# A change to a kernel

A Trainium2 kernel in raw Bass. Each change is traced through the code before it is run; then its result is given, and at the end why.

## The inputs

From the reference program:

~~~python
D_MODEL = 1024
BATCH = 1
SEQ = 512
DEPTH = 2
DEC_BATCH = 1
DEC_SEQ = 256
PAST_LEN = 128
GRID_W = 64
N_BRANCH = 3
BRANCH_WIDTH = D_MODEL // 2
ROPE_THETA = 10000.0
EPS = 1e-6
NEG = -1e30
A_QK_DIM = 64
A_V_DIM = 2 * A_QK_DIM
A_HEADS = BRANCH_WIDTH // A_V_DIM
A_QK_WIDTH = 2 * A_HEADS * A_QK_DIM
Q_BLOCK = 128
B_HEAD_DIM = 64
B_HEADS = BRANCH_WIDTH // B_HEAD_DIM
NA_KH = 8
NA_KW = 16
C_GROUPS = ((128, 1), (512, 4), (2048, 16))
C_HEAD_DIM = 128
C_HEADS_PER_GROUP = BRANCH_WIDTH // C_HEAD_DIM
C_HEADS = len(C_GROUPS) * C_HEADS_PER_GROUP
C_QKV_WIDTH = C_HEADS * C_HEAD_DIM
C_QBLOCK = 64
COL_A_Q = 0
COL_A_K = COL_A_Q + A_QK_WIDTH
COL_A_V = COL_A_K + A_QK_WIDTH
COL_B_Q = COL_A_V + BRANCH_WIDTH
COL_B_K = COL_B_Q + BRANCH_WIDTH
COL_B_V = COL_B_K + BRANCH_WIDTH
COL_C_Q = COL_B_V + BRANCH_WIDTH
COL_C_K = COL_C_Q + C_QKV_WIDTH
COL_C_V = COL_C_K + C_QKV_WIDTH
COL_Z = COL_C_V + C_QKV_WIDTH
COL_G = COL_Z + N_BRANCH * BRANCH_WIDTH
def setup_inputs(seed: int = 0) -> dict:
    key = jax.random.key(seed)
    ks = jax.random.split(key, 22)
    f32 = jnp.float32
    def nrm(k, shape, s):
        return jax.random.normal(k, shape, f32) * s
    def gain(k, shape):
        return 1.0 + 0.02 * jax.random.normal(k, shape, f32)
    return {
        'x_prompt': nrm(ks[0], (BATCH, SEQ, D_MODEL), 1.0),
        'x_sample': nrm(ks[1], (DEC_BATCH, DEC_SEQ, D_MODEL), 1.0),
        'c_prompt': nrm(ks[2], (BATCH, D_MODEL), 1.0),
        'c_sample': nrm(ks[3], (DEC_BATCH, D_MODEL), 1.0),
        'ln_g': gain(ks[4], (DEPTH, D_MODEL)),
        'w_ada': nrm(ks[5], (DEPTH, D_MODEL, 3 * D_MODEL), D_MODEL ** -0.5),
        'b_ada': nrm(ks[6], (DEPTH, 3 * D_MODEL), 0.02),
        'w_in': nrm(ks[7], (DEPTH, D_MODEL, IN_WIDTH), D_MODEL ** -0.5),
        'qn_a': gain(ks[8], (DEPTH, A_QK_DIM)),
        'kn_a': gain(ks[9], (DEPTH, A_QK_DIM)),
        'lam_q1': nrm(ks[10], (DEPTH, A_QK_DIM), 0.1),
        'lam_k1': nrm(ks[11], (DEPTH, A_QK_DIM), 0.1),
        'lam_q2': nrm(ks[12], (DEPTH, A_QK_DIM), 0.1),
        'lam_k2': nrm(ks[13], (DEPTH, A_QK_DIM), 0.1),
        'subln_a': gain(ks[14], (DEPTH, A_V_DIM)),
        'qn_b': gain(ks[15], (DEPTH, B_HEAD_DIM)),
        'kn_b': gain(ks[16], (DEPTH, B_HEAD_DIM)),
        'rpb_b': nrm(ks[17], (DEPTH, B_HEADS, 2 * NA_KH - 1, 2 * NA_KW - 1), 0.1),
        'qn_c': gain(ks[18], (DEPTH, C_HEAD_DIM)),
        'kn_c': gain(ks[19], (DEPTH, C_HEAD_DIM)),
        'w_br': nrm(ks[20], (DEPTH, N_BRANCH, BRANCH_WIDTH, D_MODEL), BRANCH_WIDTH ** -0.5),
        'w_out': nrm(ks[21], (DEPTH, D_MODEL, D_MODEL), D_MODEL ** -0.5),
    }
def setup_inputs(seed=0):
    import zlib
    import numpy as np
    out = dict(_drawn_inputs(seed))
    spreads = {}
    factors = {'ln_g': 6.128,
     'qn_a': 8.0,
     'kn_a': 8.0,
     'lam_q1': 8.0,
     'lam_k1': 8.0,
     'lam_q2': 16.746,
     'lam_k2': 4.44,
     'subln_a': 8.0,
     'qn_b': 8.0,
     'kn_b': 8.0,
     'rpb_b': 8.0,
     'qn_c': 8.0,
     'kn_c': 8.0}
    for name, (base, spread) in spreads.items():
        noise = np.random.default_rng([zlib.crc32(name.encode()), seed]).standard_normal(out[name].shape)
        drawn = base * np.exp(spread * noise) if base else spread * noise
        out[name] = __import__('jax').numpy.asarray(drawn.astype(out[name].dtype))
    for name, factor in factors.items():
        out[name] = (out[name] * factor).astype(out[name].dtype)
    return out
~~~

## The kernel

This version passes the check below. Parts that the changes do not touch are left out, as marked.

~~~python
from contextlib import ExitStack
import math
import numpy as np
import concourse.bass as bass
from concourse import mybir
F32 = mybir.dt.float32
F32R = mybir.dt.float32r
BF16 = mybir.dt.bfloat16
U16 = mybir.dt.uint16
ALU = mybir.AluOpType
ACT = mybir.ActivationFunctionType
AX = mybir.AxisListType
P = 128
# ... lines 14 to 16 left out
TOK = SEQ + DEC
# ... lines 18 to 20 left out
TILES = TOK // P
# ... lines 22 to 28 left out
HEADS = 4
NG = dict(A=1, B=1, C=3)
SEGS = dict(A=4, B=4, C=2)
# ... lines 32 to 35 left out
ROW_GAIN = dict(A=0, B=256, C=512)
# ... lines 37 to 51 left out
MERGE_ORDER = ("C", "A", "B")
PARKED = ("A", "B")
GROUP_ORDER = (("C", 0), ("zA", 0), ("C", 1), ("zA", 1), ("C", 2), ("zB", 0), ("C", 3),
               ("A", 0), ("A", 1), ("zB", 1), ("A", 2), ("A", 3),
               ("B", 0), ("B", 1), ("B", 2), ("B", 3))
# ... lines 57 to 88 left out
def layer_units(l):
    out, ada = [], [("a", l, e) for e in range(ADA_GROUPS[l])]
    def head(kind, h, g=0, middle=False):
        for t in range(TILES):
# ... lines 93 to 95 left out
    for h in range(HEADS):
        head("A", h, middle=h > 0)
    head("B", 0)
    for h in range(1, HEADS):
        head("B", h, middle=True)
    for h in range(HEADS):
# ... lines 102 to 106 left out
    for kind, j in GROUP_ORDER:
        out.extend(("s", l, kind, j, i) for i in range(len(PRODUCTS)))
        if kind in MERGE_ORDER:
# ... lines 110 to 141 left out
def last_group(g):
    return group_after(g) is None
# ... lines 144 to 149 left out
MOVES = {("B", 3, 0, 4): range(0, 4), ("B", 3, 0, 5): range(4, 7), ("C", 0, 0, 0): range(7, KC + 1)}
def normed_in_order(l):
    if l == 0:
        return [(half, k) for k in range(KC) for half in range(2)]
    return [(half, k) for half in range(2) for k in range(KC)]
def opened(u):
    if u[0] == "q":
        _, l, kind, h, g, t = u
        if g == 0 and kind in "AB" and h > 0:
            return (l, kind, h - 1, t)
        if g == 0 and kind in "BC" and h == 0:
            return (l, "A" if kind == "B" else "B", 3, t)
        if kind == "C" and g == 2 and t >= 3:
            return (l, "C", h, t - 3)
        if kind == "C" and g == 0 and h > 0 and t < 3:
            return (l, "C", h - 1, 3 + t)
    if u[0] == "a":
        n = AT[u] - AT[("q", u[1], "C", 3, 2, 5)]
        if n > 0:
            return (u[1], "C", 3, 2 + n)
    return None
OPENED = [opened(u) for u in UNITS]
ATT = [a for a in OPENED if a is not None]
AT_TILE = {a: n for n, a in enumerate(OPENED)}
ATT_AT = {a: n for n, a in enumerate(ATT)}
assert len(ATT) == len(set(ATT)) == DEPTH * 3 * HEADS * TILES
def narrow(a):
    return a[1] == "C" and a[3] < GROUPS[0][1]
def by_rows(a):
    return a[1] == "A" or narrow(a)
def b_groups(l):
    return [AT[u] for u in ([("q", l, "B", h, 0, t) for h in range(1, HEADS) for t in (1, 3, 5)]
                            + [("q", l, "C", 0, 0, t) for t in (1, 3, 5)] + [("q", l, "C", 0, 1, t) for t in (1, 3)])]
def paired(a):
    return a[1] == "B"
def second(a):
    return paired(a) and a[3] % 2 == 1
def mate(a):
    return (*a[:3], a[3] + 1) if paired(a) and a[3] % 2 == 0 else a
def steps():
    out = [{} for _ in range(6)]
    for n, a in enumerate(OPENED):
        if a is None:
            continue
        at = [n, n + 1, n + 2] * 2
        if paired(a):
            groups, p = b_groups(a[0]), 3 * a[2] + a[3] // 2
            at = groups[p:p + 3] + [g + a[3] % 2 for g in groups[p:p + 3]]
        for d, i in zip(out, at):
            d.setdefault(i, []).append(a)
    return out
SCORED, CROSSED, VALUED, TOPPED, COPIED, TAKEN = steps()
PARK_IN = {(l, "A"): AT_TILE[l, "A", HEADS - 1, TILES - 1] + 3 for l in range(DEPTH)}
PARK_IN.update({a[:2]: n for n, taken in TAKEN.items() for a in taken if a[1:] == ("B", HEADS - 1, TILES - 1)})
SWISHED_IN, KEPT_IN = ({AT[("s", *g, 0)] + d: [(g, m)] for g in SWISHED for d, m in zip(at, BLOCKS)}
                       for at in (SWISH_Y_AT, KEEP_AT))
def turned_events():
    out = []
    for n, u in enumerate(UNITS):
        if n >= 3 and OPENED[n - 3] is not None and by_rows(OPENED[n - 3]):
            out.append(("y", OPENED[n - 3]))
        if n >= 2 and UNITS[n - 2][0] in "qa":
# ... lines 212 to 220 stand in the diff
        return [("q", *u[1:5], half) for half in range(2)]
    if u[0] == "a":
        return [u]
    if u[0] in "sb":
        return []
    return [(*u[:-1], u[-1] // 2)]
FIRST_USE, LAST_USE = {}, {}
for _n, _u in enumerate(UNITS):
    for _p in pieces_of(_u):
        FIRST_USE.setdefault(_p, _n)
        LAST_USE[_p] = _n
PIECES = list(FIRST_USE)
SLOT_OF, BEFORE_IN_SLOT = {}, {}
_held = [None] * RING
BEFORE_GROUPS = {}
for _p in PIECES:
    if _p[0] == "o" and _p[2] == 0:
        BEFORE_GROUPS[_p[1]] = tuple(_held)
        _g = groups_of(_p[1])[-1]
        for _b, _u in enumerate((("s", *_g, 2), ("s", *_g, 5), ("s", *_g, 6), ("b", *_g, 3))):
            _held[_b] = ("group", _p[1], _b)
            LAST_USE[_held[_b]] = AT[_u]
    if _p[0] == "q" and _p[1] > 0 and _p[2:5] == ("A", 0, 0):
        SLOT_OF[_p], BEFORE_IN_SLOT[_p] = RING + _p[5], None
        continue
    _late = _p[0] == "z" and _p[2] == "C" or _p[0] == "a" and _p[2] == ADA_GROUPS[_p[1]] - 1
    _b = min((2, 3) if _late or _p[:4] == ("q", 1, "A", 1) else range(RING), key=lambda b: LAST_USE[_held[b]] if _held[b] else -1)
    SLOT_OF[_p], BEFORE_IN_SLOT[_p], _held[_b] = _b, _held[_b], _p
WIDTH = dict(q=PIECE, z=D, o=D, a=2 * PIECE)
STORED = {p: n for n, p in enumerate(p for p in PIECES if p[0] != "a")}
FIRST_PIECES = [[p for p in PIECES if p[:3] == ("q", l, "A") and p[3] < 2] for l in range(DEPTH)]
BY_NORM = [p for pieces in FIRST_PIECES for p in pieces]
def split_slots():
    out, before = {}, 0
    for n, p in enumerate(PIECES):
        if p in BY_NORM:
            continue
        if p[0] == "a":
            continue
        free = LAST_USE[BEFORE_IN_SLOT[p]] if BEFORE_IN_SLOT[p] else -1
        before = max(before + 1, free + 1, AT[LAYER_UNITS[p[1]][0]] + 8, min(free + 3, FIRST_USE[p] - 3))
        if p[0] == "z" and p[2:] == ("C", 0):
            before = FIRST_USE[p] - 2
        assert free < before < FIRST_USE[p] - 1, (p, free, before, FIRST_USE[p])
        out[before] = p
    return out
SPLIT_IN = split_slots()
LOW_IN = {n + (3 if p[0] == "o" and p[2] in (1, 2) else 1): p for n, p in SPLIT_IN.items()}
assert len(LOW_IN) == len(SPLIT_IN)
SPLIT_ORDER = [p for n in range(len(UNITS)) for p in
               ([SPLIT_IN[n]] if n in SPLIT_IN else
                [q for l, pieces in enumerate(FIRST_PIECES) for q in pieces if AT[LAYER_UNITS[l][0]] == n])]
class Tally:
    def __init__(self, sem, events, unit=1):
        self.sem, self.unit = sem, unit
        self.order = list(events)
        self.value = {e: unit * (n + 1) for n, e in enumerate(self.order)}
        self.told = 0
    def at(self, event):
        return self.sem, self.value[event]
# ... lines 281 to 284 left out
def build(nc, x_in, c_in, w, w_gate, w_branch, w_mod, w_first, rows, cols, ada_first, rpb, ident_in, sum_in, rope_a, rope_c, mask_c, mask_s, mask_b, lam_c, y):
    ctx = ExitStack()
    with ctx:
        place = [16512]
        t_at = {}
        def sb(name, shape, dt=F32, offset=None):
            size = int(np.prod(shape[1:])) * (2 if dt == U16 else 4)
            at = place[0] if offset is None else offset
            t = nc.alloc_sbuf_tensor_at(name, shape, dt, offset=at)
            if offset is None:
# ... lines 295 to 379 left out
        cos_a = sb("rope_a_sb", [P, 2, TILES, 32])
        cos_c = sb("rope_c_sb", [P, 2, TILES, 64])
# ... lines 382 to 416 left out
        ps_pt = pt("ps_pt", 2)
        ps_pv = pt("ps_pv", 1)
        ps_tr = pt("ps_tr", 1)
# ... lines 420 to 423 left out
        def heads_first(u):
            return u in LAYER_UNITS[u[1]][:TILES]
# ... lines 426 to 431 left out
        roped = [u for u in items if u[2] != "B"]
        adas = [u for u in UNITS if u[0] == "a"]
        zs = [u for u in UNITS if u[0] == "z"]
        bias_parts = [(l, h, part) for l in range(DEPTH) for h in range(HEADS) for part in range(4)]
# ... lines 436 to 452 left out
        rel_p_in = tally("rel_p_in", [(l, h) for l in layers for h in range(HEADS)], unit=16 * 2)
        rel_s_in = tally("rel_s_in", [(l, h) for l in layers for h in range(HEADS)], unit=16 * 4)
# ... lines 455 to 494 left out
        turned_t = tally("turned_t", TURNED)
        turned_out = tally("turned_out", TURNED)
        score_ready = tally("score_ready", ATT)
        masked = tally("masked", [a for a in ATT if a[1] != "A"])
        top_ready = tally("top_ready", [a for a in ATT if a[1] != "B"])
# ... lines 500 to 503 left out
        weight_ready = tally("weight_ready", [a for a in ATT if not narrow(a)])
# ... lines 505 to 507 left out
        v_moved = tally("v_moved", [(l, h, t) for l in layers for h in range(HEADS) for t in range(4)], unit=16 * 5)
# ... lines 509 to 512 left out
        y_ready = tally("y_ready", [a for a in ATT if by_rows(a)])
# ... lines 514 to 537 left out
        back_in = [tally(f"back_in{n}", [(l, kind) for l in layers for kind in PARKED], unit=16) for n in range(2)]
        back_hi = tally("back_hi", [(l, kind, k) for l in layers for kind in PARKED for k in range(HK)])
        back_lo = tally("back_lo", [(l, kind, k) for l in layers for kind in PARKED for k in range(HK)])
        def opens_gates(u):
            return u[0] == "z" and u[3] == 0
        def parity(g):
            return GATES.index(g) % 2
        def kept_block(a, g, block_):
            th, ch = block_
            n = len(PARKED) * g[0] + PARKED.index(g[1][1])
            return a[n, :, 2 * g[2] + ch, th * HALF:(th + 1) * HALF]
        def quadrant(a, name):
            half, k0 = {"11": (0, 0), "12": (0, HK), "21": (1, 0), "22": (1, HK)}[name]
            return a[:, k0:k0 + HK, half * HALF:(half + 1) * HALF]
        def mixed(m, part):
            if m == "S4":
                return quadrant((act_hi, act_lo)[part], "21")
            return (mix_hi, mix_lo)[part][MIXES.index(m)][:]
        def moved_in(x, part):
            return quadrant((act_hi, act_lo)[part], x[1:]) if x[0] == "X" else mixed(x, part)
        def sum_bank(u):
            return dict(P=ps_score[:, 0:HALF], R=ps_score[:, 512:512 + HALF], Q=ps_pt[:, 0:HALF])[PRODUCTS[u[4]][0]]
        def group_unit(u):
            return u[1:4]
        def output_unit(l, p):
            f, half = OUTPUTS[p]
            return ("o", l, 2 * f + half)
        def output_place(u):
            return OUTPUTS.index((u[2] // 2, u[2] % 2))
        def squared(l, n):
            return (n // 2, n % 2) if l == 0 else OUTPUTS[n]
        def last_square(l, half):
            return max(n for n in range(2 * KC) if squared(l, n)[1] == half)
        def group_of(t):
            return 0 if t < GROUPS[0][1] else 1
        ROPE = dict(A=(cos_a, 32), C=(cos_c, 64))
        def slot_of(kind, half, k):
            return (k + 1) % KC if half == 0 and kind in "AB" else k
        def move_views(a, spare, n):
            src = a[:, n, 0:SEQ].rearrange("p (x r k) -> p r k x", r=4, k=8) if n < KC else spare
            dst = spare if n == 0 else a[:, n - 1, 0:SEQ]
            return (dst if n == KC else dst.rearrange("p (r k x) -> p r k x", r=4, k=8)), src
        def out_part(k, part):
            return out_early[k][part][:] if k < len(out_early) else (act_hi, act_lo)[part][:, k, :]
        def out_views(k, dst):
            prompt = merged[:, k, 0:SEQ].rearrange("p (r k x) -> p r k x", r=4, k=8)
            return ((dst[:, 0:SEQ].rearrange("p (x r k) -> p r k x", r=4, k=8), prompt),
                    (dst[:, SEQ:TOK], merged[:, k, SEQ:TOK]))
        def bank_of(u):
            return (AT[u] % 2) * 512
        def made(u, c0, c1):
            bank = bank_of(u)
            return dict(proj=ps_proj, score=ps_score, turned=ps_pt)[bank_key(u)[0]][:, bank + c0:bank + c1]
        def tile_of(kind, h, g, part, t):
            if kind == "C" and g == 2:
                return own_v[:, t % 5, :] if part == 2 else own_qk[:, t % 2, part, :]
            if kind == "B" and h >= 2 and part == 2 and t == 0:
                return own_v[:, h - 1, :]
            b = 2 if kind == "C" and g == 1 else h % 2
            return qkv[b][:, part, t * P:(t + 1) * P]
# ... lines 598 to 604 stand in the diff
            return ps_pt[:, 512:1024] if second(a) else ps_pt[:, 0:512]
        def probs_block(a, n):
            if second(a):
                return probs[0][:, 512 * (n // 2) + 256 + n % 2 * P:512 * (n // 2) + 256 + (n % 2 + 1) * P]
            return probs_t[:, n * P:(n + 1) * P]
        def near_blocks(t):
            return (t, t + 1) if t < 3 else (0, 3)
        def bias_part(t):
            return 0 if t < 3 else t - 2
        def blocks(kind, t):
            g0, n, keys = GROUPS[group_of(t)]
            if kind == "A":
                return [(b * P, 0, g0 + b, slice(0, P)) for b in range(n)]
            if kind == "B":
                tiles = near_blocks(t) if t < 4 else (4, 5)
                return [(m * 512 + b * P, 0, vt, slice(64 * m, 64 * m + 64))
                        for m in range(2) for b, vt in enumerate(tiles)]
            return ([(b * P, 0, g0 + b, slice(0, P)) for b in range(2)]
                    + [(256 + (g - 1) * P, g, t, slice(0, P)) for g in (1, 2)])
        def near(n):
            first = AT[LAYER_UNITS[UNITS[n][1]][0]]
            back = [n - i if n - i >= first else None for i in range(4)]
            return (*(None if i is None else OPENED[i] for i in back),
                    *(None if i is None else UNITS[i] for i in back[1:]))
        block = ctx.enter_context(nc.Block())
        @block.sync
        def _(sp):
            rel_base = RPB_ALL - (RPB_PAD + 7 * 31 + 15)
            def load_biases(l, h):
                if h == 0:
                    sp.wait_ge(*xn_ready.at((l, 1, KC - 1)))
                else:
                    sp.wait_ge(*bias_ready.at((l, h - 1, 3)))
                for m in range(2):
                    src = rpb[l, 2 * h + m]
                    sp.dma_start(rel_p[:, m, :], bass.AP(src.tensor, src.offset + (rel_base + 8 - RP),
                                                         [[1, 16], [31, 8], [1, RP]])).then_inc(rel_p_in.sem, 16)
                for m in range(2):
                    src = rpb[l, 2 * h + m]
                    for j in range(2):
                        sp.dma_start(rel_s[64 * j:64 * j + 64, m, :],
                                     bass.AP(src.tensor, src.offset + (rel_base + 2 + j - RS),
                                             [[31, 4], [4, 16], [1, RS]])).then_inc(rel_s_in.sem, 16)
            def move_values(l, h, t):
                sp.wait_ge(*act_read.at(("q", l, "C", h, 0, t)))
                if h == 0:
                    sp.wait_ge(*pv_ready.at((l, "B", 2, 3)))
                dst = qkv[h % 2]
                for j, s, n in ((0, 112, 16), (0, 0, 16), (1, 16, 32), (2, 48, 32), (3, 80, 32)):
                    at = 32 * t + (s + 16) % P % 32
                    sp.dma_start(dst[at:at + n, 2, j * P:(j + 1) * P], v_new[s:s + n, t, :]).then_inc(v_moved.sem, 16)
            def load_first(k):
                if first_slots[k] in first_slots[:k]:
                    sp.wait_ge(*first_done.at(first_slots.index(first_slots[k])))
                sp.dma_start(first_ada[k][:], w_first[k]).then_inc(first_in[k], 16)
            for k in range(KC):
                sp.dma_start(merged[:, k, :], x_in[:, k, :]).then_inc(x_loaded[k], 16)
            for dst, src in ((ada_b, ada_first), (sums, sum_in)):
                sp.dma_start(dst[:], src).then_inc(first_small_in, 16)
# ... lines 664 to 696 left out
            def load_part(g, n):
                if n == 0:
# ... lines 699 to 701 left out
                    sp.wait_ge(*pv_ready.at((g[0], "C", HEADS - 1, TILES - 1)))
# ... lines 703 to 725 left out
            for p in PIECES:
# ... lines 727 to 750 left out
                if p[0] == "q" and p[5] == 0:
                    if p[2] == "B" and p[3] > 1:
                        load_biases(p[1], p[3] - 1)
                    if p[2:5] == ("C", 0, 0):
                        load_biases(p[1], HEADS - 1)
# ... lines 756 to 768 left out
        def _(pool):
# ... lines 770 to 772 left out
            def biases(l, h):
                for part, last in enumerate((2, 3, 4, 5)):
# ... lines 775 to 778 left out
                    if h > 0:
                        pool.wait_ge(*masked.at((l, "B", h - 1, last)))
# ... lines 781 to 798 left out
            for n, u in enumerate(UNITS):
                if u[0] == "q" and u[5] == 5 and (u[2] == "B" or u[2:4] == ("A", 3)) and u[2:4] != ("B", 3):
                    biases(u[1], (u[3] + 1) % HEADS)
        @block.tensor
        def _(pe):
# ... lines 804 to 810 left out
            def claim(u):
                before = BEFORE_IN_BANK[u]
                if bank_key(u)[0] == "score" and u[1] > 0:
                    pe.wait_ge(*ntop_ready.at((u[1] - 1, "C", HEADS - 1, TILES - 1)))
                elif before is None:
# ... lines 816 to 820 left out
            def multiply(u):
# ... lines 822 to 841 left out
                if x[0] == "S" and before is None:
# ... lines 843 to 861 left out
            def first_turn(k):
                pe.wait_ge(*first_copied.at(k))
                for s in range(2):
                    op = pe.matmul(ps_tr[:, 4 * k + 2 * s:4 * k + 2 * s + 2], first_row[:, k % 2, s * P:(s + 1) * P],
# ... lines 866 to 904 left out
                    if l > 0 and k == 2:
                        mean_squares(l, 1)
                if l == 0:
                    pe.wait_ge(consts_in, 16 * 2)
                for u in units:
                    for k in range(KC - APART[l], KC):
                        if u[5] == 0:
                            ready(k)
                        op = one(u, k)
                    op.then_inc(*proj_ready.inc(u))
            late_turns = {4: ((7, 0),), 5: ((4, 1),), 6: ((1, 2), (5, 3)), 7: ((2, 4), (6, 5))}
            late_groups = {6: 6, 7: 4}
            def mean_squares(l, half):
                c0, n = COLS[half]
                pe.wait_ge(*sq_added.at((l, last_square(l, half))))
                pe.matmul(ps_pt[:, half * 512:half * 512 + n], ones[:], sq_sum[half][:], start=True, stop=True
                          ).then_inc(*ms_ready.inc((l, half)))
            def scores(a):
                l, kind, h, t = a
                g0, n, _ = GROUPS[group_of(t)]
                keys = keys_of(kind, t)
                last = ("q", l, kind, h, 2, t) if kind == "C" else ("q", l, kind, h, 0, g0 + n - 1)
                pe.wait_ge(*turned_out.at(("t", last)))
                if (kind, h, t) == ("A", 0, 0):
                    pe.wait_ge(*dve_read.at(("q", l, "A", 0, 0, JOINT - 1)))
                if ATT_AT[a] and not second(a):
                    before = ATT[ATT_AT[a] - 1]
                    pe.wait_ge(*(exp_ready if before[1] == "A" else ntop_ready).at(before))
                if narrow(a):
                    v = qkv[h % 2][:, 1, :]
                    for g in range(3):
                        c0, m = (0, keys) if g == 0 else (keys + (g - 1) * P, P)
                        for i in range(4):
                            k = tile_of("C", h, g, 1, t)
                            if g == 0:
                                k = bass.AP(v.tensor, v.offset + 32 * i,
                                            [v.ap[0], [32 * ((i + 1) % 4 - i), 2], [P, 4], [1, 32]])
                            op = pe.matmul(ps_score[32 * i:32 * i + 32, c0:c0 + m],
                                           tile_of("C", h, g, 0, t)[:, 32 * i:32 * i + 32], k, start=True, stop=True)
                elif kind == "C":
                    for g in range(3):
                        lo, m = (0, keys) if g == 0 else (keys + (g - 1) * P, P)
                        kk = qkv[h % 2][:, 1, g0 * P:g0 * P + keys] if g == 0 else tile_of("C", h, g, 1, t)
                        op = pe.matmul(ps_score[:, lo:lo + m], tile_of("C", h, g, 0, t), kk, start=True, stop=True)
                else:
                    for m in range(2):
                        rows_ = slice(64 * m, 64 * m + 64)
                        q, k = qkv[h % 2][rows_, 0, t * P:(t + 1) * P], qkv[h % 2][rows_, 1, g0 * P:g0 * P + keys]
                        if kind == "B" and t < 4:
                            v = qkv[h % 2][rows_, 1, :]
                            b0, b1 = near_blocks(t)
                            k = bass.AP(v.tensor, v.offset + b0 * P, [v.ap[0], [(b1 - b0) * P, 2], [1, P]])
                        c0 = score_at(a, m)
                        op = pe.matmul(ps_score[:, c0:c0 + keys], q, k, start=True, stop=True)
                op.then_inc(*score_ready.inc(a))
            def turn_probs(a):
                kind, t = a[1], a[3]
                pe.wait_ge(*(exp_ready if narrow(a) else weight_ready).at(a))
                if a[1:] == ("A", 0, 0):
                    pe.wait_ge(*dve_read.at(("q", a[0], "A", 0, 0, TILES - 1)))
                if ATT_AT[a] and not second(a):
                    pe.wait_ge(*pt_act.at(ATT[ATT_AT[a] - 1]))
                for n, (c0, *_rest) in enumerate(blocks(kind, t)):
                    op = pe.transpose(crossed_probs(a)[:, n * P:(n + 1) * P], probs[ATT_AT[a] % 2][:, c0:c0 + P], ident[:])
                op.then_inc(*pt_ready.inc(a))
            def values(a):
                l, kind, h, t = a
                pe.wait_ge(*pt_act.at(a))
                if ATT_AT[a] and not second(a):
                    before = ATT[ATT_AT[a] - 1]
                    pe.wait_ge(*(y_ready if by_rows(before) else y_out).at(before))
                blk = blocks(kind, t)
                if narrow(a):
                    pe.wait_ge(*v_moved.at((l, h, 3)))
                    for n in range(4):
                        _, g, vt, vc = blk[n]
                        for i in range(4):
                            op = pe.matmul(ps_pv[32 * i:32 * i + 32, 0:P],
                                           probs_t[:, n * P + 32 * i:n * P + 32 * i + 32],
                                           tile_of(kind, h, g, 2, (i + n) % 4 if n < 2 else vt),
                                           start=n == 0, stop=n == 3)
                    op.then_inc(*pv_ready.inc(a))
                    return
                if kind == "B":
                    for n in range(2):
                        for m in range(2):
                            _, g, vt, vc = blk[2 * m + n]
                            j = 2 * m + n
                            c0 = P if second(a) else 0
                            op = pe.matmul(ps_pv[vc, c0:c0 + P], tile_of(kind, h, g, 2, vt)[:, vc], probs_block(a, j),
                                           start=n == 0, stop=n == 1)
                else:
                    for n, (_, g, vt, vc) in enumerate(blk):
                        pt, v = probs_t[:, n * P:(n + 1) * P], tile_of(kind, h, g, 2, vt)
                        sta, mov = (pt, v) if kind == "A" else (v, pt)
                        op = pe.matmul(ps_pv[:, 0:P], sta, mov, start=n == 0, stop=n == len(blk) - 1)
                op.then_inc(*pv_ready.inc(a))
            def turn_y(a):
                if TURNED_BEFORE[("y", a)]:
                    pe.wait_ge(*turned_out.at(TURNED_BEFORE[("y", a)]))
                pe.wait_ge(*y_ready.at(a))
                pe.transpose(turned_y(a), y_tok[:], ident[:]).then_inc(*turned_t.inc(("y", a)))
            def turn_unit(u):
                if TURNED_BEFORE[("t", u)]:
                    pe.wait_ge(*turned_out.at(TURNED_BEFORE[("t", u)]))
                if u[0] == "q":
                    pe.wait_ge(*qk_ready.at(u))
                    pe.transpose(ps_tr[:, 0:P], qk[:, 0:P], ident[:])
                    op = pe.transpose(ps_tr[:, P:2 * P], qk[:, P:2 * P], ident[:])
                else:
                    pe.wait_ge(*act_read.at(u))
                    for s in range(3):
                        op = pe.matmul(ps_tr[:, 2 * s:2 * s + 2], mod_row[:, u[2] % 2, s * P:(s + 1) * P], sums[:],
                                       start=True, stop=True)
                op.then_inc(*turned_t.inc(("t", u)))
            pe.wait_ge(ones_set, 3)
            pe.wait_ge(c_ready, 1)
            mean_squares(0, 0)
            first_columns(0)
            mean_squares(0, 1)
            for n, u in enumerate(UNITS):
                l = u[1]
                a0, a1, a2, a3, u1, u2, u3 = near(n)
                at = n - AT[LAYER_UNITS[l][0]]
# ... lines 1029 to 1032 left out
                def between(k):
# ... lines 1034 to 1036 left out
                    if k == late_groups.get(at, 1):
                        for a in SCORED.get(n, ()):
                            scores(a)
                        if a3 is not None and a3[1] == "A":
# ... lines 1041 to 1043 left out
                        if a3 is not None and narrow(a3):
# ... lines 1045 to 1047 left out
                        if u2 is not None and u2[0] in "qa" and at not in late_turns:
                            turn_unit(u2)
# ... lines 1050 to 1120 left out
        def _(act):
# ... lines 1122 to 1149 left out
            def roots(l, half):
                c0, n = COLS[half]
                act.wait_ge(*ms_ready.at((l, half)))
                act.activation(rstd_all[:, c0:c0 + n], ps_pt[:, c0:c0 + n], ACT.Ln,
# ... lines 1154 to 1192 left out
            def move_high(l, n):
                act.wait_ge(*proj_ready.at(("q", l, "B", 3, 0, 3)))
# ... lines 1195 to 1198 left out
            def turn_out(u):
                act.wait_ge(*turned_t.at(("t", u)))
                if u[0] == "q":
                    _, _, kind, h, g, t = u
                    if kind == "C" and g == 2:
                        dst = own_qk[:, t % 2, :, :]
                    else:
                        dst = qkv[2 if kind == "C" and g == 1 else h % 2][:, 0:2, t * P:(t + 1) * P]
                    if kind == "C" and g == 0 and t < 4:
                        v = qkv[h % 2][:, 0, t * P:(t + 1) * P]
                        src = ps_tr[:, 0:256].rearrange("p (a b) -> p a b", a=2)
                        act.activation(bass.AP(v.tensor, v.offset, [v.ap[0], [TOK + 16, 2], [1, 112]]), src[:, :, 0:112],
                                       ACT.Copy)
                        act.activation(bass.AP(v.tensor, v.offset + 112, [v.ap[0], [TOK - 112, 2], [1, 16]]),
                                       src[:, :, 112:P], ACT.Copy).then_inc(*turned_out.inc(("t", u)))
                        return
                    if kind == "B" and t < 4:
                        first, step = (((t - 1) * P + 64, P - 64) if t in (1, 2) else (3 * P, -3 * P) if t == 0
                                       else (2 * P + 64, P))
                        v = qkv[h % 2][:, 0, :]
                        act.activation(bass.AP(v.tensor, v.offset + first, [v.ap[0], [step, 2], [1, 64]]),
                                       ps_tr[:, 0:P].rearrange("p (g j) -> p g j", g=2), ACT.Copy)
                        act.activation(dst[:, 1, :], ps_tr[:, P:2 * P], ACT.Copy).then_inc(*turned_out.inc(("t", u)))
                        return
                    act.activation(dst, ps_tr[:, 0:256].rearrange("p (a b) -> p a b", a=2),
                                   ACT.Copy).then_inc(*turned_out.inc(("t", u)))
                else:
                    if u[2] >= 2:
                        act.wait_ge(*mod_summed.at((*u[:2], u[2] - 2)))
                    act.activation(mod_new[:, u[2] % 2, :], ps_tr[:, 0:6], ACT.Copy).then_inc(*turned_out.inc(("t", u)))
            def turn_out_y(a):
                l, kind, h, t = a
                act.wait_ge(*turned_t.at(("y", a)))
                if kind == "C":
                    may_store(l, "B")
# ... lines 1234 to 1238 left out
                act.activation(dst, src, ACT.Copy,
                               scale=sub_gain[:] if kind == "A" else 1.0).then_inc(*turned_out.inc(("y", a)))
            def may_store(l, kind):
                act.wait_ge(*park_done.at((l, kind)))
            def park(l, kind):
                last = (l, kind, HEADS - 1, TILES - 1)
                if kind == "A":
                    act.wait_ge(*turned_out.at(("y", last)))
# ... lines 1247 to 1249 left out
            def take_y(a):
                l, kind, h, t = a
                act.wait_ge(*pv_ready.at(mate(a)))
                may_store(l, "A" if kind == "B" else "B")
                c1 = P if second(a) else 0
                if kind == "B" and t < 4:
# ... lines 1256 to 1263 left out
            def take(u):
                bank = bank_of(u)
                act.wait_ge(*proj_ready.at(u))
                if u[0] == "q":
# ... lines 1268 to 1279 left out
                    if kind == "B" and h >= 2 and t > 0 or (kind, h, g) == ("C", 0, 0) and t >= 4:
                        act.wait_ge(*pv_ready.at((l, "B", h - 2 if kind == "B" else 2, 3 if t < 4 else 5)))
# ... lines 1282 to 1302 left out
            def copy_probs(a):
# ... lines 1304 to 1310 left out
                else:
                    act.activation(probs_t[:, 0:n], ps_pt[:, 0:n], ACT.Copy).then_inc(*pt_act.inc(a))
# ... lines 1313 to 1401 left out
                act.dma_start(kept_block(yz_kept, g, block_), z_sig[block_][:]).then_inc(*yz_kept_out[block_].inc(g))
            def s_high(g, c):
                i = PLACE[c]
                act.wait_ge(*(combo_ready.at((g, c)) if c in COMBOS else quarter_in[c].at(g)))
                if c == "T4" and group_before(g) is None:
                    act.wait_ge(*proj_ready.at(("z", g[0], "C", 7)))
                act.activation(s_hi[i][:], s_raw[i][:], ACT.Copy).then_inc(*s_hi_ready.inc((g, c)))
            def branch_high(g):
                b = parity(g)
                act.wait_ge(*wb_in[b].at(g))
                act.activation(wb_hi[b][:], wb_raw[b][:], ACT.Copy).then_inc(*wb_hi_ready.inc(g))
            def mix_high(l, m):
                act.wait_ge(*mix_step.at((l, *MIX_PIECES[-1])))
                if m == "S4":
                    act.wait_ge(*proj_ready.at(("z", l, "C", 7)))
                else:
                    act.wait_ge(*pv_ready.at((l, "C", HEADS - 1, TILES - 1)))
                act.activation(mixed(m, 0), mix_raw[:, MIXES.index(m)], ACT.Copy).then_inc(*mix_hi_ready.inc((l, m)))
            def back_high(l, kind, k):
                if k % 2 == 0:
                    act.wait_ge(*back_in[k // 2].at((l, kind)))
                act.activation(yz_hi[:, k, :], y_t[:, k, :], ACT.Copy).then_inc(*back_hi.inc((l, kind, k)))
            def begin_output(l):
                out_high(l, OUT_ORDER[-1])
                if l + 1 < DEPTH:
                    load_lam(l + 1)
                for p in range(3):
                    load_old(l, p)
                act.preload_act_table_set("natural_log_exp_and_others")
                if l + 1 < DEPTH:
                    lambda_exp(l + 1)
            def finish_output(u):
                l, p = u[1], output_place(u)
                f, half = OUTPUTS[p]
                c0, m = COLS[half]
                act.wait_ge(*dve_read.at(u))
                if l + 1 < DEPTH:
                    squares(l + 1, p)
                act.dma_start(y[:, f, c0:c0 + m], merged[:, f, c0:c0 + m]).then_inc(*y_kept[p % 3].inc((l, p)))
                if p + 3 < len(OUTPUTS):
                    load_old(l, p + 3)
            act.dma_start(c_t[:], c_in).then_inc(c_loaded, 16)
            act.preload_act_table_set("natural_log_exp_and_others")
            act.dma_start(lamc[:], lam_c).then_inc(lam_c_in, 16)
            act.wait_ge(c_loaded, 16)
            act.activation(c_silu[:], c_t[:], ACT.Exp, scale=-1.0).then_inc(silu_step, 1)
            for n in range(2 * KC):
                act.wait_ge(x_loaded[n // 2], 16)
                squares(0, n)
            for n, u in enumerate(UNITS):
                l = u[1]
                a0, a1, a2, a3, u1, u2, u3 = near(n)
                if u == LAYER_UNITS[l][0]:
                    norm(l)
                if u == ("q", l, "C", 0, 0, 0):
                    for i in MOVES[u[2:]]:
                        move_high(l, i)
                if u1 is not None and (u1[0] in "qa" or opens_gates(u1)):
                    take(u1)
                if u1 is not None and u1[0] == "q":
# ... lines 1462 to 1469 stand in the diff
                    if a[1] == "A":
                        y_rstds(a)
                    elif not by_rows(a):
# ... lines 1473 to 1478 stand in the diff
                    take(u1)
                for kind in PARKED:
                    if n == PARK_IN[l, kind]:
                        park(l, kind)
                if u1 is not None and u1[0] == "z" and u1[2] == "C":
                    gated_high(u1)
                if u[0] == "z" and u[2] == "C":
                    if u[3] in MIX_HI_AT:
                        mix_high(l, MIX_HI_AT[u[3]])
                    for c in FIRST_HI_AT.get(u[3], ()):
                        s_high(groups_of(l)[0], c)
                for g, m in KEPT_IN.get(n, ()):
                    keep_part(g, m)
                if u1 is not None and u1[0] == "s":
                    if u1[4] < 2:
                        keep(u1)
                    elif u1[4] > 2:
                        sigmoid(u1)
                if u[0] in "sb":
                    g, at = group_unit(u), u[4] + (0 if u[0] == "s" else len(PRODUCTS))
                    if group_before(g) is None:
                        if at == 0:
                            mix_high(l, "S4")
                        if at == 1:
                            s_high(g, "T4")
                        if at == 4:
                            branch_high(g)
                    if g[1] in PARKED and g[2] == 0 and at in (3, 4):
                        for k in (2 * at - 6, 2 * at - 5):
                            back_high(l, g[1], k)
                    if after_swish(g):
                        for c in OWN_HI_AT.get(at, ()):
                            s_high(g, c)
                    if g in GATES and gate_after(g) and at == (2 if group_before(g) else 5):
                        branch_high(gate_after(g))
                    if not last_group(g):
                        for c in (SHORT_HI_AT if g in SWISHED else HI_AT).get(at, ()):
                            s_high(group_after(g), c)
                    else:
                        for k in OUT_HI_AT.get((u[0], u[4]), ()):
                            out_high(l, k)
                if u == ("z", l, "C", 2) and l + 1 < DEPTH:
                    act.wait_ge(*qk_ready.at(("q", l, "C", 3, 2, 5)))
                    act.wait_ge(*mod_summed.at(("a", l, ADA_GROUPS[l] - 1)))
                    load_params(l + 1)
                if u1 is not None and u1[0] == "b" and u[0] == "o":
                    begin_output(l)
                if n in SPLIT_IN:
                    high_part(SPLIT_IN[n])
                if u[0] == "q" and u[2] == "B":
                    for i in MOVES.get(u[2:], ()):
                        move_high(l, i)
                if u1 is not None and u1[0] == "o":
                    finish_output(u1)
                if u[0] == "o" and l + 1 < DEPTH:
                    norm_beside_outputs(l, output_place(u))
                if u == LAYER_UNITS[l][-1]:
                    finish_output(u)
            for p in range(2 * KC - 3, 2 * KC):
                act.wait_ge(*y_kept[p % 3].at((DEPTH - 1, p)))
        @block.vector
        def _(dve):
# ... lines 1541 to 1553 left out
            def prepare_rows(l):
# ... lines 1555 to 1561 left out
                for kind, d in (("A", 64), ("B", 64), ("C", 128)):
# ... lines 1563 to 1587 left out
            def first_gain(k):
# ... lines 1589 to 1592 left out
                dve.tensor_tensor(mod[:, k:k + 9:8, :], ps_tr[:, 4 * k:4 * k + 4].rearrange("p (f g) -> p f g", g=2),
# ... lines 1594 to 1614 left out
                dve.scalar_tensor_tensor(out=normed[:, slot_of("A", half, k), c0:c0 + n],
                                         in0=merged[:, k, c0:c0 + n],
                                         scalar=gain[:, k, half:half + 1], in1=rstd_all[:, c0:c0 + n],
                                         op0=ALU.mult, op1=ALU.mult).then_inc(*xn_ready.inc((l, half, k)))
# ... lines 1619 to 1725 left out
            def tops(a):
# ... lines 1727 to 1741 left out
                elif kind == "B":
# ... lines 1743 to 1764 left out
                if kind != "B":
# ... lines 1766 to 1769 left out
            def divisors(a):
# ... lines 1771 to 1777 left out
                if narrow(a):
                    return
                if kind != "A":
                    for m in range(n):
                        part = probs[i % 2][:, 512 * m:512 * m + keys] if kind == "B" else probs[i % 2][:, 0:keys + 256]
# ... lines 1783 to 1793 left out
            def scale_y(a):
# ... lines 1795 to 1798 left out
                if narrow(a):
# ... lines 1800 to 1807 left out
            def modulate(u):
# ... lines 1809 to 1811 left out
                dve.wait_ge(*turned_out.at(("t", u)))
                dve.tensor_tensor(mod[:].rearrange("p f g -> p (f g)")[:, 2 * s0:2 * s0 + n], mod_new[:, e % 2, 0:n],
                                  col[:, COL_ADA + 2 * s0:COL_ADA + 2 * s0 + n], ALU.add).then_inc(*mod_summed.inc(u))
            def gate(u):
# ... lines 1816 to 1824 left out
                if by_rows(last):
                    dve.wait_ge(*turned_out.at(("y", last)))
# ... lines 1827 to 1841 left out
            def move_low(l, n):
                dve.wait_ge(*proj_ready.at(("q", l, "B", 3, 0, 3)))
# ... lines 1844 to 2012 left out
            for n, u in enumerate(UNITS):
                l = u[1]
                a0, a1, a2, a3, u1, u2, u3 = near(n)
# ... lines 2016 to 2019 left out
                if u == ("q", 0, "B", 0, 0, 0):
# ... lines 2021 to 2024 left out
                if u3 is not None and u3[0] == "a":
# ... lines 2026 to 2028 left out
                first_tops = TILES <= n - AT[LAYER_UNITS[l][0]] <= TILES + 1
                if first_tops and a0 is not None:
                    tops(a0)
                if u1 is not None and u1[0] == "q":
                    item_begin(u1)
                if u1 is not None and u1[0] == "z":
                    gate(u1)
                if u2 is not None and u2[0] == "z" and u2[2] == "C":
                    gated_low(u2)
                if u1 is not None and u1[0] == "s":
                    add_up(u1)
                swishes = u2 is not None and u2[0] == "s" and group_unit(u2) in SWISHED and u2[4] > 2
                if swishes and u2[4] != 4:
                    swish(u2)
                if u1 is not None and u1[0] == "b":
                    merge(u1)
                if u[0] in "sb":
# ... lines 2046 to 2051 left out
                    if group_before(g) is None:
# ... lines 2053 to 2069 left out
                if swishes and u2[4] == 4:
                    swish(u2)
# ... lines 2072 to 2076 left out
                if u1 is not None and u1[0] == "q":
# ... lines 2078 to 2082 left out
                if a2 is not None and by_rows(a2):
# ... lines 2084 to 2100 left out
                if u[0] == "q" and u[2] == "B":
                    for i in MOVES.get(u[2:], ()):
                        move_low(l, i)
                if u1 is not None and u1[0] == "b" and u[0] == "o":
                    begin_output(l)
                if u1 is not None and u1[0] == "o":
# ... lines 2107 to 2171 left out
def _weights(w_in, w_br, w_out):
    q0 = dict(A=0, B=1536, C=3072)
    z0, g0 = 7680, 9216
    w = np.zeros((len(STORED), P, PIECE), np.float32)
    for p, at in STORED.items():
# ... lines 2177 to 2189 left out
    for n, (l, kind, j) in enumerate(ALL_GROUPS):
# ... lines 2191 to 2194 left out
    for n, (l, kind, j) in enumerate(GATES):
# ... lines 2196 to 2238 left out
~~~

## The check

Each version is built for the chip and then run in the instruction-level simulator with its race detector on. The run must end, and the outputs must be finite and agree with the reference within bounds. A version can fail by a data race, a semaphore race, a deadlock, NaN or inf, wrong values, a read of memory that it has not written, or a refusal by the build. The simulator fills memory that was never written with NaN and refuses most reads of bytes that still belong to an earlier tile.

## Change 1, to the kernel above

~~~diff
--- before.py
+++ after.py
@@ -212,9 +212,9 @@
             out.append(("t", UNITS[n - 2]))
     return out
 TURNED = turned_events()
-def turned_in_narrow(e):
-    return e[0] == "y" and narrow(e[1])
-TURNED_BEFORE = {e: next((b for b in reversed(TURNED[:n]) if turned_in_narrow(b) == turned_in_narrow(e)), None)
+def turned_place(e):
+    return "t" if e[0] == "t" else "narrow" if narrow(e[1]) else "y"
+TURNED_BEFORE = {e: next((b for b in reversed(TURNED[:n]) if turned_place(b) == turned_place(e)), None)
                  for n, e in enumerate(TURNED)}
 def pieces_of(u):
     if u[0] == "q":
@@ -598,7 +598,7 @@
         def keys_of(kind, t):
             return 256 if kind in "BC" else GROUPS[group_of(t)][2]
         def turned_y(a):
-            return ps_pt[:, 512:512 + P] if narrow(a) else ps_tr[:, 0:P]
+            return ps_pt[:, 512:512 + P] if narrow(a) else ps_tr[:, 256:256 + P]
         def score_at(a, m):
             return 512 * m + (256 if second(a) else 0)
         def crossed_probs(a):
@@ -1462,8 +1462,6 @@
                     rstds(u1)
                 if a3 is not None and by_rows(a3):
                     turn_out_y(a3)
-                if u2 is not None and u2[0] in "qa":
-                    turn_out(u2)
                 for a in TOPPED.get(n, ()):
                     exps(a)
                 for a in TAKEN.get(n, ()):
@@ -1473,6 +1471,8 @@
                         take_y(a)
                 for a in COPIED.get(n, ()):
                     copy_probs(a)
+                if u2 is not None and u2[0] in "qa":
+                    turn_out(u2)
                 if opens_gates(u):
                     act.preload_act_table_set("sigmoid_and_others")
                 if u1 is not None and u1[0] == "z" and not opens_gates(u1):
~~~

### Trace

1. The hunks.
- Hunk 1: `TURNED_BEFORE` now chains three classes ("t", "narrow", "y") instead of two (narrow y, everything else). It sets the `turned_out` waits in `turn_y` and `turn_unit`.
- Hunk 2: the non-narrow `turned_y(a)` moves from `ps_tr[:, 0:P]` to `ps_tr[:, 256:256 + P]`.
- Hunks 3 and 4: on ACT, `turn_out(u2)` moves from right after `turn_out_y(a3)` to after `exps`, `y_rstds`/`take_y` and `copy_probs`.

2. Banks. `ps_tr = pt("ps_tr", 1)`. The body of `pt` is left out. `ps_pt = pt("ps_pt", 2)` is indexed up to column 1024, and `bank_of` steps by 512, so the argument counts banks of 512 fp32 and `ps_tr` is one bank. Columns 256:384 are bytes 1024 to 1535 of 2048, in bounds. `turn_unit` writes columns 0:256 (0:6 for "a" units) of that same bank on all 128 partitions.

3. Who uses the moved region. `by_rows(a)` is kind A or narrow C, so class "y" is the A tiles. The writer is `pe.transpose(turned_y(a), y_tok[:], ident[:])`. The reader is `turn_out_y`, after `act.wait_ge(*turned_t.at(("y", a)))`. Its `src` is in lines 1234 to 1238, which are left out. The write precedes the read through `turned_t`. A transpose into PSUM and an ACT read of PSUM are legal operands.

4. Unit indices, layer 0, counted from the first unit. `TILES` = 768/128 = 6. Lines 93 to 95 of `head` are left out; if they add no other units, A head 0 is units 0 to 5 and head 1 is units 6 to 11. `opened(("q",0,"A",1,0,t))` = (0,"A",0,t), so `OPENED[6+t]` is A head 0, tile t. `TURNED` appends y(`OPENED[n-3]`) and then t(`UNITS[n-2]`):
- n=8: t(U6).
- n=9: y(A,0,0), t(U7).
- n=10: y(A,0,1), t(U8).
The last A tile, (A,3,5), is opened by ("B",0,0,5), and three steps later unit n-2 is again a "q" unit.

5. Waits before the change. At n=9, y(A,0,0) waited for `turned_out` of t(U6), and t(U7) waited for `turned_out` of y(A,0,0). Each `turn_y` or `turn_unit` write into `ps_tr` followed the completion of the ACT read before it, so in these events PE and ACT alternated strictly on the bank.

6. Waits after the change. At n=9, y(A,0,0) has no predecessor and waits only on `y_ready`. t(U7) waits on `turned_out` of t(U6) and on `qk_ready.at(U7)`. At n=10, y(A,0,1) waits on y(A,0,0), and t(U8) waits on t(U7). The cross waits between "y" and "t" are gone.

7. Does another line order the t(U7) transposes against ACT's read of y(A,0,0)? PE issues `turn_y`, whose completion increments `turned_t`. ACT's `turn_out_y` then reads columns 256:384. PE proceeds, in the same step, to `turn_unit(u2)`, which writes columns 0:256.
- `turned_out` of t(U6) comes from ACT's step 8, before this read.
- `qk_ready.at(U7)` comes from a producer that is left out. In the printed ACT order, the work for U7 (`take(u1)`, `rstds(u1)`) falls in step 8, also before this read.
- `scores(a0)` waits on `turned_out` of head 0's group-last unit and on `exp_ready` of the previous tile, which is ACT step 8.
- The PE lines between the two calls (1041 to 1043 and 1045 to 1047) are left out.
No printed wait lies after ACT's step-9 read. The Trainium skill, "PSUM — Partial Sum Buffer", states that a TensorE write and a ScalarE read on one bank and quadrant collide even on disjoint columns, and that guarding must be by bank, not by address. This pair is unordered on one bank, and it recurs for every A tile.

8. The reverse pair: ACT's step-9 `turn_out(U7)` reads columns 0:256, and PE's step-10 `turn_y(A,0,1)` writes columns 256:384. PE waits `y_ready.at((A,0,1))`, fed through DVE, presumably from `y_rstds`. The moved `turn_out` now comes after `y_rstds` of step 9. `TAKEN` places (A,0,1) at n+2 = 9, so that chain does not cover the read. `scores` at step 10 waits for `exp_ready` from step 9, which is also issued before the moved `turn_out`. On the printed lines this is a second unordered pair.

9. Tally order. `turned_out` follows `TURNED`, y then t in each step. ACT still issues `turn_out_y` before `turn_out`, so the counts match. Semaphore values keep their meaning.

10. Can the move deadlock? ACT's `exps(a0)` now precedes `turn_out(u2)` in step n, so `scores(a0)` must not need t(u2) of the same step.
- A: at n=6, a0=(A,0,0) needs tile 3 of head 0, turned at n=5. At n=10, tile 4 needs U5, turned at n=7.
- C: a unit (g=2, t=3) opens tile 0, which needs (g=2, t=0) = U(n-3), turned at step n-1.
- C, next head: (g=0, t=2) opens tile 5, three units back if the heads are contiguous.
- B: scores for head 0 start at head 1, t=1, and need tile 3 of head 0, which is long done.
Every needed increment is issued in an earlier ACT step, so no cycle forms.

11. Weighing. The addresses are disjoint and each region is ordered with itself, so the data flow is intact, and the semaphores and the deadlock check close. What remains is the dropped cross wait on the single bank `ps_tr`. From the first A output at n=9, a PE transpose and an ACT read of that bank are unordered. The doubt is a covering wait in the omitted PE lines. The forecast is a data race reported as a PSUM bank conflict on `ps_tr`.

Verdict before the run: it fails with a data race (chance of passing: 17 in 100).

### Result

The version failed with a data race.

~~~text
PsumBankConflict: PSUM bank conflict (core 0): PE WRITE(ps_tr) and the earlier Activation READ(ps_tr) both use PSUM bank 7, partitions 0-31, and nothing orders them: the earlier instruction is Activation instruction #119 and engine PE is only synchronized with Activation instructions through #117.
Prior Instruction I-17726 : ACT Activation wait:S[turned_t]>=7 out=[dt.float32@qkv1_79_set:[[2304, 128], [768, 2], [1, 128]]] in=[dt.float32@ps_tr_set:[[512, 128], [1, 256]], 0, 1, 0] func=ActivationFunctionType.Copy  update:S[turned_out]++1
Current Instruction I-1689 :  PE Matmult wait:S[y_ready]>=1 out=[dt.float32@ps_tr_set+256:[[512, 128], [1, 128]]] in=[dt.float32@ident_168_set:[[128, 128], [1, 128]], dt.float32@y_tok_111_set:[[128, 128], [1, 128]]] start_tensor_calc=True stop_tensor_calc=True is_transpose=True tile_size=(128, 128) tile_position=(0, 0)  update:S[turned_t]++1
~~~

## Why change 1 failed

Another version passed the same check. Against the failing version:

~~~diff
--- before.py
+++ after.py
@@ -212,9 +212,7 @@
             out.append(("t", UNITS[n - 2]))
     return out
 TURNED = turned_events()
-def turned_place(e):
-    return "t" if e[0] == "t" else "narrow" if narrow(e[1]) else "y"
-TURNED_BEFORE = {e: next((b for b in reversed(TURNED[:n]) if turned_place(b) == turned_place(e)), None)
+TURNED_BEFORE = {e: next((b for b in reversed(TURNED[:n]) if b[0] == e[0]), None)
                  for n, e in enumerate(TURNED)}
 def pieces_of(u):
     if u[0] == "q":
@@ -598,7 +596,7 @@
         def keys_of(kind, t):
             return 256 if kind in "BC" else GROUPS[group_of(t)][2]
         def turned_y(a):
-            return ps_pt[:, 512:512 + P] if narrow(a) else ps_tr[:, 256:256 + P]
+            return ps_pt[:, 512:512 + P]
         def score_at(a, m):
             return 512 * m + (256 if second(a) else 0)
         def crossed_probs(a):
@@ -964,6 +962,8 @@
                     pe.wait_ge(*dve_read.at(("q", a[0], "A", 0, 0, TILES - 1)))
                 if ATT_AT[a] and not second(a):
                     pe.wait_ge(*pt_act.at(ATT[ATT_AT[a] - 1]))
+                if (kind, h, t) == ("B", 0, 1):
+                    pe.wait_ge(*turned_out.at(("y", (l, "A", HEADS - 1, TILES - 1))))
                 for n, (c0, *_rest) in enumerate(blocks(kind, t)):
                     op = pe.transpose(crossed_probs(a)[:, n * P:(n + 1) * P], probs[ATT_AT[a] % 2][:, c0:c0 + P], ident[:])
                 op.then_inc(*pt_ready.inc(a))
~~~

The message pairs an ACT read of `ps_tr` columns 0:256 with a PE transpose into `ps_tr` at +256. If the units are contiguous, `TURNED` holds t(U0) to t(U6) as events 1 to 7. `turned_t>=7` with output `qkv1` is then `turn_out` of U6 (A, head 1, tile 0), in ACT's step 8. `y_ready>=1` is `turn_y` of (A,0,0), event 8.

In the starting kernel that transpose waited for `turned_out` of t(U6). With `turned_place` it has no predecessor. The moved `turn_out(u2)` now follows `y_rstds` and `copy_probs`, so the `y_ready` chain orders PE only through #117 (likely `y_rstds`), short of #119.

The rule comes from the Trainium skill, "PSUM — Partial Sum Buffer", and the message agrees with it: two engines on one bank and quadrant collide even on disjoint columns. If the two overlap in time, a chip would raise `PSUM_COLLISION`, and the read could return wrong data (not run).

The passing version returns `ps_pt[:, 512:512 + P]` for every y and chains all y events with `b[0] == e[0]`. The y transposes leave `ps_tr`, which cures both this pair and the trace's opposite pair. The added wait in `turn_probs` aims to guard that bank against B's second tiles, whose `crossed_probs` also use `ps_pt[:, 512:1024]`. Its `h` and `l` are not bound inside `turn_probs`, so the printed lines do not show when it fires.

The trace in hindsight. Steps 2 and 6 decided it: `ps_tr` is one bank, and y(A,0,0) "waits only on `y_ready`". Step 8 found the reported kind of pair, an ACT `turn_out` read against a PE `turn_y` write, but one trip late. The message names t(U6), event 7, against y(A,0,0), not t(U7) against y(A,0,1). Step 7 led with the opposite pair, which the message does not report, and took PE's order from left-out lines. Step 4 assumed contiguous units, which `turned_t>=7` with `qkv1` supports only up to U6. Head 1 is built with `middle` true, and the lines that use it are left out, so the later indices stay unconfirmed. Step 8 guessed that `y_ready` follows `y_rstds`. The result settles the doubt of step 11 for the reported pair: no omitted PE wait covers it.

To carry over. When a wait chain is split because two users move to disjoint columns of a PSUM tensor, check whether those columns share one 2 KiB bank. Test both directions, starting with the first event of the new chain, which has no predecessor to wait on.
